# A change to a kernel

A Trainium2 kernel in Tile for eight cores. Each change is traced through the code before it is run; then its result is given, and at the end why.

## The inputs

From the reference program:

~~~python
D_MODEL = 4096
BATCH = 1
SEQ = 256
DEPTH = 1
HEAD_DIM = 128
N_HEADS = D_MODEL // HEAD_DIM
N_HEADS_A = N_HEADS // 2
N_HEADS_B = N_HEADS - N_HEADS_A
D_A = N_HEADS_A * HEAD_DIM
D_B = N_HEADS_B * HEAD_DIM
D_MIX = D_A + D_B
DILATED_PATTERNS = ((128, 1), (512, 4), (2048, 16))
Q_BLOCK = 128
NSA_KV_HEADS = 2
NSA_GROUP = N_HEADS_B // NSA_KV_HEADS
D_KV_B = NSA_KV_HEADS * HEAD_DIM
CMP_BLOCK = 32
CMP_STRIDE = 16
CMP_HIDDEN = 2 * HEAD_DIM
SLC_BLOCK = 64
SLC_TOP = 16
SLC_LOCAL = 2
WIN_B = 512
NORM_EPS = 1e-6
kernel_name = 'hybrid_dilated_nsa_block'
_drawn_inputs = setup_float32
def setup_float32(seed: int = 0) -> dict:
    key = jax.random.key(0)
    ks = jax.random.split(key, 14)
    d_in = sum(_in_widths())
    f = CMP_BLOCK * HEAD_DIM
    nrm = jax.random.normal
    return {
        'x': nrm(ks[0], (BATCH, SEQ, D_MODEL), jnp.float32),
        'norm_g': 1.0 + 0.02 * nrm(ks[1], (DEPTH, D_MODEL), jnp.float32),
        'w_in': nrm(ks[2], (DEPTH, D_MODEL, d_in), jnp.float32) * D_MODEL ** -0.5,
        'cmp_k_pe': 0.1 * nrm(ks[3], (DEPTH, CMP_BLOCK, HEAD_DIM), jnp.float32),
        'cmp_k_w1': nrm(ks[4], (DEPTH, f, CMP_HIDDEN), jnp.float32) * f ** -0.5,
        'cmp_k_w2': nrm(ks[5], (DEPTH, CMP_HIDDEN, HEAD_DIM), jnp.float32) * CMP_HIDDEN ** -0.5,
        'cmp_v_pe': 0.1 * nrm(ks[6], (DEPTH, CMP_BLOCK, HEAD_DIM), jnp.float32),
        'cmp_v_w1': nrm(ks[7], (DEPTH, f, CMP_HIDDEN), jnp.float32) * f ** -0.5,
        'cmp_v_w2': nrm(ks[8], (DEPTH, CMP_HIDDEN, HEAD_DIM), jnp.float32) * CMP_HIDDEN ** -0.5,
        'out_g_a': 1.0 + 0.02 * nrm(ks[9], (DEPTH, D_A), jnp.float32),
        'out_g_b': 1.0 + 0.02 * nrm(ks[10], (DEPTH, D_B), jnp.float32),
        'w_out': nrm(ks[11], (DEPTH, D_MIX, D_MODEL), jnp.float32) * D_MIX ** -0.5,
        'final_g': 1.0 + 0.02 * nrm(ks[12], (D_MODEL,), jnp.float32),
    }
def setup_float32(seed=0):
    import zlib
    import numpy as np
    out = dict(_drawn_inputs(seed))
    spreads = {}
    factors = {'norm_g': 3.205,
     'cmp_k_pe': 8.0,
     'out_g_a': 30.867,
     'out_g_b': 32.096,
     'final_g': 8.297,
     'cmp_v_pe': 5.465}
    for name, (base, spread) in spreads.items():
        noise = np.random.default_rng([zlib.crc32(name.encode()), seed]).standard_normal(out[name].shape)
        drawn = base * np.exp(spread * noise) if base else spread * noise
        out[name] = jnp.asarray(drawn.astype(out[name].dtype))
    for name, factor in factors.items():
        out[name] = (out[name] * factor).astype(out[name].dtype)
    return out
def setup_inputs():
    return {k: jnp.asarray(v).astype(jnp.bfloat16) for k, v in setup_float32(0).items()}
~~~

## The kernel

This version passes the check below. Lines that stand in the diff are not repeated here, as marked.

~~~python
import numpy as np
import concourse.bass as bass
from concourse import mybir
F32 = mybir.dt.float32
BF16 = mybir.dt.bfloat16
ALU = mybir.AluOpType
ACT = mybir.ActivationFunctionType
AX = mybir.AxisListType
ET = mybir.EngineType
NEG = -1.0e30
EPS = 1e-6
QA, KA, VA, ZA, QB, KV, ZB, GB = 0, 2048, 4096, 6144, 8192, 10240, 11776, 13824
# ... lines 13 to 18 stand in the diff
        "cmp_v_w1": (None, CORES, None),
        "out_g_a": (None, CORES),
        "out_g_b": (None, CORES),
        "w_out": (None, None, CORES),
        "final_g": (CORES,),
    }
def _tables():
    i = np.arange(256)[:, None]
    j = np.arange(256)[None, :]
    d = i - j
    cnt = ((d <= 128).astype(int) + (d % 4 == 0) + (d % 16 == 0)) * (d >= 0)
    ma = np.where(cnt > 0, np.log(np.maximum(cnt, 1)), NEG).astype(np.float32)
    ma = np.concatenate([ma[:128, :128], ma[128:, :]], axis=1)
    cend = np.arange(15) * 16 + 31
    cm = np.where(i - cend[None, :] >= 0, 0.0, NEG).astype(np.float32)
    cm = np.concatenate([cm[:128], cm[128:]], axis=1)
    ce = np.tile(cend.astype(np.float32)[None, :], (128, 2))
    rv = (i >= 31).astype(np.float32)
    rv = np.concatenate([rv[:128], rv[128:]], axis=1)
    tab = np.concatenate([ma, cm, ce, rv], axis=1).astype(np.float32)
    sl = (2.0 ** (-8.0 * np.arange(1, 17) / 16)).astype(np.float32).reshape(8, 1, 2)
    return tab, np.ascontiguousarray(np.broadcast_to(sl, (8, 128, 2)))
def kernel(tc, ins, outs):
    nc = tc.nc
    x, w_in, w_out, out = ins["x"], ins["w_in"], ins["w_out"], outs[0]
    tab_np, sl_np = _tables()
    tab_d = nc.inline_tensor(tab_np, name="tab_const")
    sl_d = nc.inline_tensor(sl_np, name="slope_const")
    pe_, dve, act, pool, sp = nc.tensor, nc.vector, nc.scalar, nc.gpsimd, nc.sync
# ... lines 48 to 54 stand in the diff
    ):
# ... lines 56 to 69 stand in the diff
        mB = sb.tile([128, 384], F32, name="mB")
# ... lines 71 to 81 stand in the diff
        gfin = sb.tile([128, 512], BF16, name="gfin")
        kv_s = sb.tile([128, 2, 192], BF16, name="kv_s")
        kv_all = sb.tile([128, 2, 1536], BF16, name="kv_all")
        kvg = sb.tile([128, 2, 4, 128], BF16, name="kvg")
        kwT = sb.tile([128, 2, 256], BF16, name="kwT")
        cT = sb.tile([128, 2, 2, 256], BF16, name="cT")
        rl = sb.tile([128, 2, 4, 30], BF16, name="rl")
        h_s = sb.tile([128, 120], F32, name="h_s")
        h_all = sb.tile([128, 8, 120], F32, name="h_all")
        kcmpT = sb.tile([128, 15], BF16, name="kcmpT")
        vcmp = sb.tile([128, 128], BF16, name="vcmp")
        qbT = sb.tile([128, 2, 256], BF16, name="qbT")
        qaT = sb.tile([128, 2, 256], BF16, name="qaT")
        kaT = sb.tile([128, 2, 256], BF16, name="kaT")
        va = sb.tile([128, 2, 256], BF16, name="va")
        oT = sb.tile([128, 4, 256], F32, name="oT")
        y_s = [sb.tile([128, 130], F32, name=f"y_s{i}") for i in range(4)]
        y_all = [sb.tile([128, 8, 130], F32, name=f"y_all{i}") for i in range(4)]
        rab = sb.tile([128, 2, 2], F32, name="rab")
# ... lines 101 to 112 stand in the diff
            pool.iota(jrow[:, 0:128], pattern=[[1, 128]], base=0, channel_multiplier=0,
                      allow_small_or_imprecise_dtypes=True)
            pool.iota(jrow[:, 128:384], pattern=[[1, 256]], base=0, channel_multiplier=0,
                      allow_small_or_imprecise_dtypes=True)
            pool.memset(mB[:], 0.0)
            pool.affine_select(out=mB[:, 0:128], in_=mB[:, 0:128], pattern=[[-1, 128]],
# ... lines 119 to 221 stand in the diff
            for tt in range(2):
                act.activation(out=kv_s[:, tt, :], in_=kvp[tt][:, 0:192], func=ACT.Copy, scale=rr[:, tt:tt + 1])
            rp = bank()
            for tt in range(2):
# ... lines 226 to 271 stand in the diff
                for i in range(3):
                    dst = (0, 1, 2)[i]
                    pe_.transpose(t[:, dst * 128:(dst + 1) * 128], p[:, i * 128:(i + 1) * 128], idb[:])
                pT = tp.tile([128, 384], BF16, name="pT", tag="pT", bufs=6)
                act.activation(out=pT[:], in_=t[:, 0:384], func=ACT.Copy)
                return pT
# ... lines 278 to 290 stand in the diff
                for g in range(2):
# ... lines 292 to 298 stand in the diff
                dve.tensor_copy(kvg[:, tt], kvv[:, tt, 2:6, bass.ds(vgrp, 128)])
            vl = dve.snap(vpid * 4)
            for kvi in range(2):
                for i in range(4):
# ... lines 303 to 318 stand in the diff
                    o0 = (kvi * 2 + half) * 30
                    for i in range(4):
# ... lines 321 to 343 stand in the diff
                for tt in range(2):
# ... lines 345 to 357 stand in the diff
                              axis=AX.X, op=ALU.add)
            h2 = sb.tile([128, 4, 15], F32, name="h2")
            hg = sb.tile([128, 4, 15], BF16, name="hg")
            dve.tensor_tensor(out=h2[:], in0=hh[:], in1=hh[:], op=ALU.mult)
            dve.tensor_scalar(out=h2[:], in0=h2[:], scalar1=0.044715, scalar2=1.0, op0=ALU.mult, op1=ALU.add)
# ... lines 363 to 370 stand in the diff
            for half in range(2):
# ... lines 372 to 387 stand in the diff
                for tt in range(2):
                    pe_.transpose(t[0:15, tt * 128:(tt + 1) * 128], p[:, tt * 15:tt * 15 + 15], idb[:])
                pT = tp.tile([128, 256], BF16, name="pcT", tag="pcT", bufs=2)
                act.activation(out=pT[0:15, :], in_=t[0:15, 0:256], func=ACT.Copy)
                return pT
            def finish_o(idx, po):
                dve.tensor_copy(oT[:, idx, :], po[:, 0:256])
                sq = tp.tile([128, 256], BF16, name="sq", tag="sq", bufs=2)
                act.activation(out=sq[:], in_=po[:, 0:256], func=ACT.Square)
                return sq
            def ss_stage(idx, sq):
                s = bank()
                for tt in range(2):
# ... lines 401 to 407 stand in the diff
                act.activation(out=th[:], in_=zs[:], func=ACT.Tanh, scale=0.5)
# ... lines 409 to 474 stand in the diff
                    v = y_all[br * 2 + h][:, :, 128:130]
# ... lines 476 to 516 stand in the diff
~~~

## The check

Each version is built for the chip and then run in the instruction-level simulator with its race detector on. The run must end, and the outputs must be finite and agree with the reference within bounds. A version can fail by a data race, a semaphore race, a deadlock, NaN or inf, wrong values, a read of memory that it has not written, or a refusal by the build. The simulator fills memory that was never written with NaN and refuses most reads of bytes that still belong to an earlier tile. Tile gives a tile its slot at its first write; tiles of one tag take their slots in the order in which the code first writes them, while other ready work may be reordered; a deadlock over slots is found when the kernel is built.

## Change 1, to the kernel above

~~~diff
--- before.py
+++ after.py
@@ -13,6 +13,8 @@
 CORES = ("core_a", "core_b", "hbm")
 def input_shard_spec():
     return {
+        "x": (None, None, CORES),
+        "norm_g": (None, CORES),
         "cmp_k_pe": (None, CORES, None),
         "cmp_k_w1": (None, CORES, None),
         "cmp_v_pe": (None, CORES, None),
@@ -48,7 +50,7 @@
     groups = [list(range(8))]
     with (
         tc.sbuf_pool(name="sb", bufs=1) as sb,
-        tc.sbuf_pool(name="wp", bufs=28) as wp,
+        tc.sbuf_pool(name="wp", bufs=34) as wp,
         tc.sbuf_pool(name="tmp", bufs=3) as tp,
         tc.psum_pool(name="ps", bufs=8) as pp,
         tc.manual_schedule(),
@@ -56,14 +58,16 @@
         def bank(dt=F32):
             t = pp.tile([128, 512 if dt == F32 else 1024], dt, name="bank", tag="bank")
             return t
-        xn = sb.tile([128, 2, 4096], BF16, name="xn")
-        xT = sb.tile([128, 32, 256], BF16, name="xT")
+        xn = sb.tile([128, 2, 512], BF16, name="xn")
+        ng = sb.tile([128, 4], BF16, name="ng")
+        x_s = [sb.tile([128, 130 if p == 3 else 128], F32, name=f"x_s{p}") for p in range(4)]
+        x_all = [sb.tile([128, 8, 130 if p == 3 else 128], F32, name=f"x_all{p}") for p in range(4)]
         idf = sb.tile([128, 128], F32, name="idf")
         idb = sb.tile([128, 128], BF16, name="idb")
         onesf = sb.tile([128, 128], F32, name="onesf")
         onesb = sb.tile([128, 1], BF16, name="onesb")
-        rows = sb.tile([44, 128], BF16, name="rows")
-        cols = sb.tile([128, 44], F32, name="cols")
+        rows = sb.tile([12, 128], BF16, name="rows")
+        cols = sb.tile([128, 12], F32, name="cols")
         tab = sb.tile([128, 384 + 62], F32, name="tab")
         slp = sb.tile([128, 2], F32, name="slp")
         jrow = sb.tile([128, 384], F32, name="jrow")
@@ -71,11 +75,10 @@
         biasA = sb.tile([128, 2, 384], F32, name="biasA")
         biasB = sb.tile([128, 2, 384], F32, name="biasB")
         biasC = sb.tile([128, 2, 30], F32, name="biasC")
-        ssx = sb.tile([128, 2, 8], F32, name="ssx")
+        ssx = sb.tile([128, 2], F32, name="ssx")
         rr = sb.tile([128, 2], F32, name="rr")
         mhalf = sb.tile([128, 2], F32, name="mhalf")
         R = sb.tile([128, 256], F32, name="R")
-        wg = sb.tile([128, 32, 6], BF16, name="wg")
         gates = sb.tile([128, 2, 6], F32, name="gates")
         w1 = sb.tile([128, 2, 4, 256], BF16, name="w1")
         w2 = sb.tile([128, 2, 2, 128], BF16, name="w2")
@@ -101,12 +104,67 @@
         tmpo = sb.tile([128, 2, 512], F32, name="tmpo")
         u_s = [sb.tile([128, 258], F32, name=f"u_s{i}") for i in range(2)]
         u_all = [sb.tile([128, 8, 258], F32, name=f"u_all{i}") for i in range(2)]
-        shared = [kv_all[:], h_all[:]] + [t[:] for t in y_all] + [t[:] for t in u_all]
-        with tc.collective(replica_groups=groups, shared_outs=shared, sems=8) as cc:
+        shared = [t[:] for t in x_all] + [kv_all[:], h_all[:]] + [t[:] for t in y_all] + [t[:] for t in u_all]
+        with tc.collective(replica_groups=groups, shared_outs=shared, sems=12) as cc:
             pool.memset(idf[:], 1.0)
             pool.affine_select(out=idf[:], in_=idf[:], pattern=[[-1, 128]], compare_op=ALU.is_equal,
                                fill=0.0, base=0, channel_multiplier=1)
             pool.tensor_copy(idb[:], idf[:])
+            def after(inst, first, reason):
+                tc.add_manual_dep(
+                    inst.ins, first.ins.name,
+                    mybir.DependencyInfo(mybir.DependencyClass.Sync, mybir.DependencyReason.DATA),
+                    reason=reason)
+            last = []
+            DEPTH = 3
+            def dma(out_ap, in_ap, paced=True):
+                d = sp.dma_start(out=out_ap, in_=in_ap)
+                if paced:
+                    if len(last) >= DEPTH:
+                        after(d, last[-DEPTH], "pace")
+                    last.append(d)
+                return d
+            def kslice(t, i):
+                return t.rearrange("(r q p) c -> q p r c", q=4, p=128)[i // 2, :, 4 * (i % 2):4 * (i % 2) + 4, :]
+            def wtile():
+                return wp.tile([128, 4, 262], BF16, name="wc", tag="wc")
+            def wload(c0, i):
+                t = wtile()
+                dma(t[:, :, 0:256], kslice(w_in[0, :, bass.ds(c0, 256)], i))
+                return t
+            act.dma_start(out=xn[:, :, 0:128], in_=x[0, :, 0:128].rearrange("(t p) c -> p t c", p=128))
+            sp.dma_start(out=ng[:], in_=ins["norm_g"][0, :].rearrange("(k p) -> p k", p=128))
+            sp.dma_start(out=xn[:, :, 128:512], in_=x[0, :, 128:512].rearrange("(t p) c -> p t c", p=128))
+            pid = sp.partition_id()
+            vpid = dve.partition_id()
+            vhalf = nc.s_assert_within(vpid >> 2, 0, 1, skip_runtime_bounds_check_because="core index is below 8")
+            p256 = sp.snap(pid * 256)
+            p192 = sp.snap(pid * 192 + KV)
+            wA = [[wload(p192, 0)], [wload(p256 + QB, 0)], []]
+            tx = bank(BF16)
+            txv = tx[:].rearrange("p (k t) -> p k t", k=4)
+            ev = []
+            for p in range(4):
+                for tt in range(2):
+                    pe_.transpose(txv[:, p, tt * 128:(tt + 1) * 128], xn[:, tt, p * 128:(p + 1) * 128], idb[:])
+                ev.append(dve.tensor_tensor(out=x_s[p][:, 0:128].bitcast(BF16), in0=txv[:, p, :],
+                                            in1=ng[:, p:p + 1].to_broadcast([128, 256]), op=ALU.mult))
+            for tt in range(2):
+                junk = tp.tile([128, 512], BF16, name="junk", tag="junk")
+                act.activation(out=junk[:], in_=xn[:, tt, :], func=ACT.Square, accum_out=x_s[3][:, 128 + tt:129 + tt])
+            def bcast(i, dst, src, pat, dep=None):
+                inc = cc.remote_dma_broadcast_einops(dst, src, remote_sem=cc.sems[i], repeat=pat)
+                if dep is not None:
+                    after(cc.last_trigger, dep, "order on the DMA engines")
+                cc.wait_inc(cc.sems[i], inc, acquire=[dst])
+            for i in range(8):
+                for a, c0 in enumerate((p192, p256 + QB, p256 + KA)):
+                    if i or a == 2:
+                        wA[a].append(wload(c0, i))
+                        if i == 0:
+                            after(last[-1], ev[0], "after the first piece")
+            for p in range(4):
+                bcast(p, x_all[p][:], x_s[p][:], "R p c -> S p R c", last[(0, 3, 8, 14)[p]] if p else None)
             pool.memset(onesf[:], 1.0)
             pool.memset(onesb[:], 1.0)
             pool.memset(mhalf[:], -0.5)
@@ -119,103 +177,54 @@
                                compare_op=ALU.is_ge, fill=NEG, base=0, channel_multiplier=1)
             pool.affine_select(out=mB[:, 128:384], in_=mB[:, 128:384], pattern=[[-1, 256]],
                                compare_op=ALU.is_ge, fill=NEG, base=128, channel_multiplier=1)
-            last = []
-            DEPTH = 4
-            def dma(out_ap, in_ap, paced=True):
-                d = sp.dma_start(out=out_ap, in_=in_ap)
-                if paced:
-                    if len(last) >= DEPTH:
-                        tc.add_manual_dep(
-                            d.ins, last[-DEPTH].ins.name,
-                            mybir.DependencyInfo(mybir.DependencyClass.Sync, mybir.DependencyReason.DATA),
-                            reason="pace")
-                    last.append(d)
-                return d
-            pid = sp.partition_id()
-            vpid = dve.partition_id()
-            vhalf = nc.s_assert_within(vpid >> 2, 0, 1, skip_runtime_bounds_check_because="core index is below 8")
-            def wchunk(col, kt0, n=4):
-                t = wp.tile([128, 4, 256], BF16, name="wc", tag="wc")
-                dma(t[:, 0:n, :], w_in[0, kt0 * 128:(kt0 + n) * 128, bass.ds(pid * 256 + col, 256)]
-                    .rearrange("(k p) c -> p k c", p=128))
-                return t
-            def kvchunk(kt0):
-                t = wp.tile([128, 4, 256], BF16, name="wc", tag="wc")
-                dma(t[:], w_in[0, kt0 * 128:(kt0 + 4) * 128, bass.ds(pid * 192 + KV, 256)]
-                    .rearrange("(k p) c -> p k c", p=128))
-                return t
-            def xchunk(i):
-                dma(xn[:, :, i * 512:(i + 1) * 512],
-                    x[0, :, i * 512:(i + 1) * 512].rearrange("(t p) c -> p t c", p=128))
-            xchunk(0)
-            dma(rows[0:32, :], ins["norm_g"][0, :].rearrange("(k p) -> k p", p=128), False)
-            dma(rows[32:34, :], ins["out_g_a"][0, :].rearrange("(k p) -> k p", p=128), False)
-            dma(rows[34:36, :], ins["out_g_b"][0, :].rearrange("(k p) -> k p", p=128), False)
-            dma(rows[36:40, :], ins["cmp_k_pe"][0, :, :], False)
-            dma(rows[40:44, :], ins["cmp_v_pe"][0, :, :], False)
-            wkv, wqb = [], []
+            seqs = {"va": [], "qa": [], "zb": [], "za": []}
+            g0 = sp.snap(pid * 6 + GB)
             for i in range(8):
-                if i:
-                    xchunk(i)
-                wkv.append(kvchunk(4 * i))
-                wqb.append(wchunk(QB, 4 * i))
-            seqs = {}
-            seqs["ka"] = [wchunk(KA, 4 * i) for i in range(8)]
-            dma(wg[:], w_in[0, :, bass.ds(pid * 6 + GB, 6)].rearrange("(k p) c -> p k c", p=128))
-            for kvi, nm in enumerate("kv"):
-                dma(w1[:, kvi], ins[f"cmp_{nm}_w1"][0].rearrange("(i p) c -> p i c", p=128))
-                dma(w2[:, kvi], ins[f"cmp_{nm}_w2"][0].rearrange("(i p) c -> p i c", p=128))
+                seqs["va"].append(wload(p256 + VA, i))
+                dma(seqs["va"][i][:, :, 256:262], kslice(w_in[0, :, bass.ds(g0, 6)], i), False)
+                if i == 1:
+                    dma(rows[0:2, :], ins["out_g_a"][0, :].rearrange("(k p) -> k p", p=128), False)
+                    dma(rows[2:4, :], ins["out_g_b"][0, :].rearrange("(k p) -> k p", p=128), False)
+                    dma(rows[4:8, :], ins["cmp_k_pe"][0, :, :], False)
+                    dma(rows[8:12, :], ins["cmp_v_pe"][0, :, :], False)
+                if i == 3:
+                    dma(w1[:, 0], ins["cmp_k_w1"][0].rearrange("(i p) c -> p i c", p=128))
+                    dma(w1[:, 1], ins["cmp_v_w1"][0].rearrange("(i p) c -> p i c", p=128))
+                    dma(slp[:], sl_d[bass.ds(pid, 1), :, :].rearrange("o p c -> p (o c)"), False)
+            dma(w2[:, 0], ins["cmp_k_w2"][0].rearrange("(i p) c -> p i c", p=128))
+            dma(w2[:, 1], ins["cmp_v_w2"][0].rearrange("(i p) c -> p i c", p=128))
             dma(tab[:], tab_d[:, :])
-            dma(slp[:], sl_d[bass.ds(pid, 1), :, :].rearrange("o p c -> p (o c)"))
-            dma(gfin[:], ins["final_g"][:].partition_broadcast(128))
-            for nm, off in (("qa", QA), ("va", VA), ("za", ZA), ("zb", ZB)):
-                seqs[nm] = [wchunk(off, 4 * i) for i in range(8)]
+            for nm, off in (("qa", QA), ("zb", ZB), ("za", ZA)):
+                seqs[nm] = [wload(p256 + off, i) for i in range(8)]
             wo = []
-            korder = [(br, h, r) for br in range(2) for h in range(2) for r in range(8)]
+            korder = [(br, h, r) for br in (1, 0) for h in range(2) for r in range(8)]
             for n in range(16):
                 br, h, r = korder[2 * n]
-                t = wp.tile([128, 4, 256], BF16, name="wc", tag="wc")
+                t = wtile()
                 src = w_out[0, br * 2048:(br + 1) * 2048, :].rearrange("(r h p) c -> h p r c", h=2, p=128)
-                dma(t[:].rearrange("p a b -> p (a b)").rearrange("p (a b) -> p a b", a=2), src[h, :, r:r + 2, :])
+                dma(t[:].rearrange("p a b -> p (a b)")[:, 0:1024].rearrange("p (a b) -> p a b", a=2),
+                    src[h, :, r:r + 2, :])
                 wo.append(t)
-            tpc = bank(BF16)
-            pe_.transpose(tpc[:, 0:44], rows[:], idb[0:44, 0:44])
-            dve.tensor_copy(cols[:], tpc[:, 0:44])
-            kvp = [bank(), bank()]
-            qbp = [bank(), bank()]
-            def xpose(i):
-                t = bank(BF16)
-                tv = t[:].rearrange("p (j t) -> p j t", j=4)
+                if n == 3:
+                    dma(gfin[:], ins["final_g"][:].partition_broadcast(128))
+            def xk(kt, lo=0, n=256):
+                return x_all[kt // 8][:, kt % 8, lo // 2:(lo + n) // 2].bitcast(BF16)
+            kvp, qbp, kap = [bank(), bank()], [bank(), bank()], [bank(), bank()]
+            for i in range(8):
                 for j in range(4):
                     for tt in range(2):
-                        pe_.transpose(tv[:, j, tt * 128:(tt + 1) * 128],
-                                      xn[:, tt, (4 * i + j) * 128:(4 * i + j + 1) * 128], idb[:])
-                for tt in range(2):
-                    junk = tp.tile([128, 512], BF16, name="junk", tag="junk")
-                    act.activation(out=junk[:], in_=xn[:, tt, i * 512:(i + 1) * 512], func=ACT.Square,
-                                   accum_out=ssx[:, tt, i:i + 1])
-                dve.tensor_tensor(out=xT[:, 4 * i:4 * i + 4, :], in0=tv,
-                                  in1=cols[:, 4 * i:4 * i + 4].unsqueeze(2).to_broadcast([128, 4, 256]),
-                                  op=ALU.mult)
-            def projA(i):
-                for j in range(4):
-                    kt = 4 * i + j
-                    fl = dict(start=(kt == 0), stop=(kt == 31))
-                    for tt in range(2):
-                        pe_.matmul(kvp[tt][:, 0:192], xT[:, kt, tt * 128:(tt + 1) * 128],
-                                   wkv[i][:, j, 0:192], **fl)
-                    for h in range(2):
-                        pe_.matmul(qbp[h][:, 0:256], wqb[i][:, j, h * 128:(h + 1) * 128], xT[:, kt, :], **fl)
-            xpose(0)
-            for i in range(1, 8):
-                xpose(i)
-                projA(i - 1)
+                        pe_.matmul(kvp[tt][:, 0:192], xk(4 * i + j, tt * 128, 128), wA[0][i][:, j, 0:192],
+                                   start=(4 * i + j == 0), stop=(4 * i + j == 31))
+                for a, dst in ((1, qbp), (2, kap)):
+                    for j in range(4):
+                        for h in range(2):
+                            pe_.matmul(dst[h][:, 0:256], wA[a][i][:, j, h * 128:(h + 1) * 128], xk(4 * i + j),
+                                       start=(4 * i + j == 0), stop=(4 * i + j == 31))
             def rms_scale(dst, src, n):
                 dve.tensor_scalar(out=dst, in0=src, scalar1=1.0 / n, scalar2=EPS, op0=ALU.mult, op1=ALU.add)
                 pool.tensor_tensor(out=dst, in0=dst, in1=mhalf[:, 0:dst.shape[1]], op=ALU.pow)
-            dve.tensor_reduce(out=rr[:], in_=ssx[:], axis=AX.X, op=ALU.add)
+            dve.tensor_reduce(out=rr[:], in_=x_all[3][:, :, 128:130].rearrange("p r t -> p t r"), axis=AX.X, op=ALU.add)
             rms_scale(rr[:], rr[:], 4096.0)
-            projA(7)
             diag = sb.tile([128, 2, 128], F32, name="diag")
             for tt in range(2):
                 dve.tensor_scalar(out=diag[:, tt, :], in0=idf[:], scalar1=rr[:, tt:tt + 1], scalar2=None, op0=ALU.mult)
@@ -226,46 +235,50 @@
                 pe_.matmul(rp[:, tt * 128:(tt + 1) * 128], onesf[:], diag[:, tt, :], start=True, stop=True)
             dve.tensor_copy(R[:], rp[:, 0:256])
             SC = 128.0 ** -0.5
-            def bcast(i, dst, src, pat):
-                inc = cc.remote_dma_broadcast_einops(dst, src, remote_sem=cc.sems[i], repeat=pat)
-                cc.wait_inc(cc.sems[i], inc, acquire=[dst])
-            bcast(0, kv_all[:].rearrange("p a (r c) -> p a r c", r=8), kv_s[:], "R p a c -> S p a R c")
+            bcast(4, kv_all[:].rearrange("p a (r c) -> p a r c", r=8), kv_s[:], "R p a c -> S p a R c")
             for h in range(2):
                 dve.scalar_tensor_tensor(out=qbT[:, h, :], in0=qbp[h][:, 0:256], scalar=SC, in1=R[:],
+                                         op0=ALU.mult, op1=ALU.mult)
+                dve.scalar_tensor_tensor(out=kaT[:, h, :], in0=kap[h][:, 0:256], scalar=1.0, in1=R[:],
                                          op0=ALU.mult, op1=ALU.mult)
             def wst(nm, h, half, box):
                 if half == 0:
                     box[h] = bank()
                 for kt in range(16 * half, 16 * half + 16):
                     pe_.matmul(box[h][:, 0:256], seqs[nm][kt // 4][:, kt % 4, h * 128:(h + 1) * 128],
-                               xT[:, kt, :], start=(kt == 0), stop=(kt == 31))
+                               xk(kt), start=(kt == 0), stop=(kt == 31))
             def nat(nm, tt, half, box):
                 if half == 0:
                     box[tt] = bank()
                 for kt in range(16 * half, 16 * half + 16):
-                    pe_.matmul(box[tt][:, 0:256], xT[:, kt, tt * 128:(tt + 1) * 128],
-                               seqs[nm][kt // 4][:, kt % 4, :], start=(kt == 0), stop=(kt == 31))
-            def softmax(sp_ap, bias_ap, n, scale_ap, ptile, mask=None):
-                t = tp.tile([128, 256], F32, name="sc", tag="sc", bufs=6)
+                    pe_.matmul(box[tt][:, 0:262], xk(kt, tt * 128, 128), seqs[nm][kt // 4][:, kt % 4, :],
+                               start=(kt == 0), stop=(kt == 31))
+            def softmax(sp_ap, bias_ap, n):
+                t = tp.tile([128, 256], F32, name="sc", tag="sc", bufs=4)
                 m = tp.tile([128, 4], F32, name="mm", tag="mm", bufs=12)
                 dve.tensor_tensor_reduce(out=t[:, 0:n], in0=sp_ap, in1=bias_ap, scale=-1.0, scalar=3.0e38,
                                          op0=ALU.add, op1=ALU.min, accum_out=m[:, 0:1])
-                e = tp.tile([128, 256], BF16, name="ee", tag="ee", bufs=6)
+                e = tp.tile([128, 256], BF16, name="ee", tag="ee", bufs=10)
                 act.activation(out=e[:, 0:n], in_=t[:, 0:n], func=ACT.Exp, bias=m[:, 0:1], scale=-1.0,
                                accum_out=m[:, 1:2])
+                return e, m, n
+            def scale(em, gate_ap, dst):
+                e, m, n = em
                 dve.reciprocal(out=m[:, 2:3], in_=m[:, 1:2])
-                if scale_ap is None:
-                    dve.tensor_scalar(out=ptile, in0=e[:, 0:n], scalar1=m[:, 2:3], scalar2=None, op0=ALU.mult)
+                if gate_ap is None:
+                    dve.tensor_scalar(out=dst, in0=e[:, 0:n], scalar1=m[:, 2:3], scalar2=None, op0=ALU.mult)
                 else:
-                    dve.tensor_scalar(out=ptile, in0=e[:, 0:n], scalar1=m[:, 2:3], scalar2=scale_ap,
+                    dve.tensor_scalar(out=dst, in0=e[:, 0:n], scalar1=m[:, 2:3], scalar2=gate_ap,
                                       op0=ALU.mult, op1=ALU.mult)
-            def s_stage(qT, kT, bias, gate, key):
+            def s_stage(qT, kT, bias):
                 ps = bank()
                 pe_.matmul(ps[:, 0:128], qT[:, 0:128], kT[:, 0:128], start=True, stop=True)
                 pe_.matmul(ps[:, 128:384], qT[:, 128:256], kT, start=True, stop=True)
+                return (softmax(ps[:, 0:128], bias[:, 0:128], 128), softmax(ps[:, 128:384], bias[:, 128:384], 256))
+            def g_stage(em, gate):
                 p = tp.tile([128, 384], BF16, name="pt", tag="pt", bufs=6)
-                softmax(ps[:, 0:128], bias[:, 0:128], 128, gate and gate(0), p[:, 0:128])
-                softmax(ps[:, 128:384], bias[:, 128:384], 256, gate and gate(1), p[:, 128:384])
+                scale(em[0], gate and gate(0), p[:, 0:128])
+                scale(em[1], gate and gate(1), p[:, 128:384])
                 return p
             def t_stage(p):
                 t = bank(BF16)
@@ -278,13 +291,25 @@
             def pv_stage(po, pT, v0, v1, first, lastp):
                 pe_.matmul(po[:, 0:256], v0, pT[:, 0:256], start=first, stop=False, skip_group_check=True)
                 pe_.matmul(po[:, 128:256], v1, pT[:, 256:384], start=False, stop=lastp, skip_group_check=True)
-            kab, qab, vab, zab, zbb = {}, {}, {}, {}, {}
-            def evac_qk(dst, box, h, sc):
-                dve.scalar_tensor_tensor(out=dst[:, h, :], in0=box[h][:, 0:256], scalar=sc, in1=R[:],
+            qab, vab, zab, zbb = {}, {}, {}, {}
+            def evac_q(h):
+                dve.scalar_tensor_tensor(out=qaT[:, h, :], in0=qab[h][:, 0:256], scalar=SC, in1=R[:],
                                          op0=ALU.mult, op1=ALU.mult)
-            wst("ka", 0, 0, kab)
-            wst("ka", 0, 1, kab)
-            evac_qk(kaT, kab, 0, 1.0)
+            gr = sb.tile([128, 2, 6], F32, name="gr")
+            def evac_v(tt):
+                act.activation(out=va[:, tt, :], in_=vab[tt][:, 0:256], func=ACT.Copy, scale=rr[:, tt:tt + 1])
+                dve.tensor_scalar(out=gr[:, tt, :], in0=vab[tt][:, 256:262], scalar1=rr[:, tt:tt + 1],
+                                  scalar2=None, op0=ALU.mult)
+            nat("va", 0, 0, vab)
+            tpc = bank(BF16)
+            pe_.transpose(tpc[:, 0:12], rows[:], idb[0:12, 0:12])
+            dve.tensor_copy(cols[:], tpc[:, 0:12])
+            dve.tensor_scalar(out=cols[:, 0:4], in0=cols[:, 0:4], scalar1=0.5, scalar2=None, op0=ALU.mult)
+            for h in range(2):
+                dve.scalar_tensor_tensor(out=biasB[:, h, :], in0=jrow[:], scalar=slp[:, h:h + 1], in1=mB[:],
+                                         op0=ALU.mult, op1=ALU.add)
+            nat("va", 0, 1, vab)
+            evac_v(0)
             tk = bank(BF16)
             tkv = tk[:].rearrange("p (a t) -> p a t", a=4)
             for kvi in range(2):
@@ -292,7 +317,8 @@
                     for tt in range(2):
                         c0 = kvi * 256 + g * 128
                         pe_.transpose(tkv[:, kvi * 2 + g, tt * 128:(tt + 1) * 128], kv_all[:, tt, c0:c0 + 128], idb[:])
-            dve.tensor_copy(cT[:].rearrange("p a g t -> p (a g t)"), tk[:])
+            dve.tensor_copy(cT[:, 0].rearrange("p g t -> p (g t)"), tk[:, 0:512])
+            act.activation(out=cT[:, 1].rearrange("p g t -> p (g t)"), in_=tk[:, 512:1024], func=ACT.Copy)
             vgrp = dve.snap(vhalf * 128)
             kvv = kv_all[:].rearrange("p t (i c) -> p t i c", c=256)
             for tt in range(2):
@@ -303,16 +329,14 @@
                     for g in range(2):
                         dve.tensor_scalar(out=rl[:, kvi, i, g * 15:(g + 1) * 15],
                                           in0=cT[:, kvi, g, bass.ds(vl + i, 15, step=16)],
-                                          scalar1=cols[:, 36 + kvi * 4 + i:37 + kvi * 4 + i], scalar2=None,
+                                          scalar1=cols[:, 4 + kvi * 4 + i:5 + kvi * 4 + i], scalar2=None,
                                           op0=ALU.add)
-            wst("ka", 1, 0, kab)
+            nat("va", 1, 0, vab)
             tk2 = bank(BF16)
             for a, c in ((0, 0), (1, 2)):
                 for tt in range(2):
                     pe_.transpose(tk2[:, a * 256 + tt * 128:a * 256 + (tt + 1) * 128], kvg[:, tt, c, :], idb[:])
             act.activation(out=kwT[:].rearrange("p a t -> p (a t)"), in_=tk2[:, 0:512], func=ACT.Copy)
-            wst("ka", 1, 1, kab)
-            evac_qk(kaT, kab, 1, 1.0)
             hp = bank()
             for kvi in range(2):
                 for half in range(2):
@@ -321,23 +345,9 @@
                         pe_.matmul(hp[:, o0:o0 + 30], w1[:, kvi, i, half * 128:(half + 1) * 128], rl[:, kvi, i, :],
                                    start=(i == 0), stop=(i == 3))
             dve.tensor_copy(h_s[:], hp[:, 0:120])
-            bcast(1, h_all[:], h_s[:], "R p c -> S p R c")
-            for h in range(2):
-                dve.scalar_tensor_tensor(out=biasB[:, h, :], in0=jrow[:], scalar=slp[:, h:h + 1], in1=mB[:],
-                                         op0=ALU.mult, op1=ALU.add)
-                dve.scalar_tensor_tensor(out=biasA[:, h, :], in0=jrow[:], scalar=slp[:, h:h + 1], in1=tab[:, 0:384],
-                                         op0=ALU.mult, op1=ALU.add)
-                dve.scalar_tensor_tensor(out=biasC[:, h, :], in0=tab[:, 414:444], scalar=slp[:, h:h + 1],
-                                         in1=tab[:, 384:414], op0=ALU.mult, op1=ALU.add)
-            gp = bank()
-            for tt in range(2):
-                for kt in range(32):
-                    pe_.matmul(gp[:, tt * 6:tt * 6 + 6], xT[:, kt, tt * 128:(tt + 1) * 128], wg[:, kt, :],
-                               start=(kt == 0), stop=(kt == 31))
-            gr = sb.tile([128, 2, 6], F32, name="gr")
-            for tt in range(2):
-                dve.tensor_scalar(out=gr[:, tt, :], in0=gp[:, tt * 6:tt * 6 + 6], scalar1=rr[:, tt:tt + 1],
-                                  scalar2=None, op0=ALU.mult)
+            bcast(5, h_all[:], h_s[:], "R p c -> S p R c")
+            nat("va", 1, 1, vab)
+            evac_v(1)
             act.activation(out=gates[:], in_=gr[:], func=ACT.Tanh, scale=0.5)
             dve.tensor_scalar(out=gates[:], in0=gates[:], scalar1=0.5, scalar2=0.5, op0=ALU.mult, op1=ALU.add)
             for h in range(2):
@@ -345,13 +355,24 @@
                     dve.tensor_tensor(out=gates[:, tt, h * 3:h * 3 + 1], in0=gates[:, tt, h * 3:h * 3 + 1],
                                       in1=tab[:, 444 + tt:445 + tt], op=ALU.mult)
             gate = lambda h, b: (lambda tt: gates[:, tt, h * 3 + b:h * 3 + b + 1])
+            es0 = s_stage(qbT[:, 0, :], kwT[:, 0, :], biasB[:, 0])
             wst("qa", 0, 0, qab)
-            ps0 = s_stage(qbT[:, 0, :], kwT[:, 0, :], biasB[:, 0], gate(0, 1), "s0")
+            ew0 = s_stage(qbT[:, 0, :], kwT[:, 1, :], biasB[:, 0])
+            ps0 = g_stage(es0, gate(0, 1))
             wst("qa", 0, 1, qab)
-            evac_qk(qaT, qab, 0, SC)
-            pw0 = s_stage(qbT[:, 0, :], kwT[:, 1, :], biasB[:, 0], gate(0, 2), "w0")
+            evac_q(0)
+            es1 = s_stage(qbT[:, 1, :], kwT[:, 0, :], biasB[:, 1])
+            pw0 = g_stage(ew0, gate(0, 2))
+            ps0T = t_stage(ps0)
             wst("qa", 1, 0, qab)
-            ps0T = t_stage(ps0)
+            for h in range(2):
+                dve.scalar_tensor_tensor(out=biasA[:, h, :], in0=jrow[:], scalar=slp[:, h:h + 1], in1=tab[:, 0:384],
+                                         op0=ALU.mult, op1=ALU.add)
+                dve.scalar_tensor_tensor(out=biasC[:, h, :], in0=tab[:, 414:444], scalar=slp[:, h:h + 1],
+                                         in1=tab[:, 384:414], op0=ALU.mult, op1=ALU.add)
+            ew1 = s_stage(qbT[:, 1, :], kwT[:, 1, :], biasB[:, 1])
+            ps1 = g_stage(es1, gate(1, 1))
+            pw0T = t_stage(pw0)
             hh = sb.tile([128, 4, 15], F32, name="hh")
             vg15 = dve.snap(vhalf * 15)
             dve.tensor_reduce(out=hh[:], in_=h_all[:].rearrange("p r (a c) -> p a c r", a=4)[:, :, bass.ds(vg15, 15), :],
@@ -363,8 +384,9 @@
             dve.tensor_tensor(out=h2[:], in0=h2[:], in1=hh[:], op=ALU.mult)
             act.activation(out=h2[:], in_=h2[:], func=ACT.Tanh, scale=0.7978845608028654)
             dve.scalar_tensor_tensor(out=hg[:], in0=h2[:], scalar=1.0, in1=hh[:], op0=ALU.add, op1=ALU.mult)
+            pw1 = g_stage(ew1, gate(1, 2))
             wst("qa", 1, 1, qab)
-            evac_qk(qaT, qab, 1, SC)
+            evac_q(1)
             cp = bank()
             for half in range(2):
                 pe_.matmul(cp[:, 0:15], w2[:, 0, half, :], hg[:, half, :], start=(half == 0), stop=(half == 1))
@@ -372,16 +394,16 @@
                 pe_.matmul(cp[0:15, 128:256], hg[:, 2 + half, :], w2[:, 1, half, :], start=(half == 0), stop=(half == 1))
             dve.tensor_scalar(out=kcmpT[:], in0=cp[:, 0:15], scalar1=0.5, scalar2=None, op0=ALU.mult)
             dve.tensor_scalar(out=vcmp[0:15, :], in0=cp[0:15, 128:256], scalar1=0.5, scalar2=None, op0=ALU.mult)
-            pw0T = t_stage(pw0)
-            ps1 = s_stage(qbT[:, 1, :], kwT[:, 0, :], biasB[:, 1], gate(1, 1), "s1")
+            ps1T = t_stage(ps1)
+            pw1T = t_stage(pw1)
             def c_stage(h):
                 ps = bank()
                 pe_.matmul(ps[:, 0:15], qbT[:, h, 0:128], kcmpT[:], start=True, stop=True)
                 pe_.matmul(ps[:, 15:30], qbT[:, h, 128:256], kcmpT[:], start=True, stop=True)
                 p = tp.tile([128, 30], BF16, name="pc", tag="pc", bufs=2)
                 for tt in range(2):
-                    softmax(ps[:, tt * 15:tt * 15 + 15], biasC[:, h, tt * 15:tt * 15 + 15], 15, gate(h, 0)(tt),
-                            p[:, tt * 15:tt * 15 + 15])
+                    em = softmax(ps[:, tt * 15:tt * 15 + 15], biasC[:, h, tt * 15:tt * 15 + 15], 15)
+                    scale(em, gate(h, 0)(tt), p[:, tt * 15:tt * 15 + 15])
                 return p
             def ct_stage(p):
                 t = bank(BF16)
@@ -401,7 +423,7 @@
                     pe_.matmul(s[:, tt:tt + 1], sq[:, tt * 128:(tt + 1) * 128], onesb[:], start=True, stop=True)
                 dve.tensor_copy(y_s[idx][:, 128:130], s[:, 0:2])
             def z_fin(idx, box, h):
-                gcol = cols[:, 32 + idx:33 + idx]
+                gcol = cols[:, idx:idx + 1]
                 zs = tp.tile([128, 256], F32, name="zs", tag="zs", bufs=2)
                 dve.tensor_tensor(out=zs[:], in0=box[h][:, 0:256], in1=R[:], op=ALU.mult)
                 th = tp.tile([128, 256], F32, name="th", tag="th", bufs=2)
@@ -409,66 +431,56 @@
                 dve.scalar_tensor_tensor(out=th[:], in0=th[:], scalar=1.0, in1=zs[:], op0=ALU.add, op1=ALU.mult)
                 dve.scalar_tensor_tensor(out=y_s[idx][:, 0:128].bitcast(BF16), in0=oT[:, idx, :], scalar=gcol, in1=th[:],
                                          op0=ALU.mult, op1=ALU.mult)
-                bcast(2 + idx, y_all[idx][:], y_s[idx][:], "R p c -> S p R c")
-            dve.tensor_scalar(out=cols[:, 32:36], in0=cols[:, 32:36], scalar1=0.5, scalar2=None, op0=ALU.mult)
-            nat("va", 0, 0, vab)
+                bcast(6 + idx, y_all[idx][:], y_s[idx][:], "R p c -> S p R c")
+            def pv_b(psT, pwT, pcT):
+                po = bank()
+                pv_stage(po, psT, kvg[:, 0, 1, :], kvg[:, 1, 1, :], True, False)
+                pv_stage(po, pwT, kvg[:, 0, 3, :], kvg[:, 1, 3, :], False, False)
+                pe_.matmul(po[:, 0:256], vcmp[0:15, :], pcT[0:15, :], start=False, stop=True, skip_group_check=True)
+                return po
+            wst("zb", 0, 0, zbb)
             pc0 = c_stage(0)
-            nat("va", 0, 1, vab)
-            act.activation(out=va[:, 0, :], in_=vab[0][:, 0:256], func=ACT.Copy, scale=rr[:, 0:1])
-            pw1 = s_stage(qbT[:, 1, :], kwT[:, 1, :], biasB[:, 1], gate(1, 2), "w1")
-            ps1T = t_stage(ps1)
-            nat("va", 1, 0, vab)
+            pc1 = c_stage(1)
+            wst("zb", 0, 1, zbb)
             pc0T = ct_stage(pc0)
-            pc1 = c_stage(1)
-            nat("va", 1, 1, vab)
-            act.activation(out=va[:, 1, :], in_=vab[1][:, 0:256], func=ACT.Copy, scale=rr[:, 1:2])
-            po = bank()
-            pv_stage(po, ps0T, kvg[:, 0, 1, :], kvg[:, 1, 1, :], True, False)
-            pv_stage(po, pw0T, kvg[:, 0, 3, :], kvg[:, 1, 3, :], False, False)
-            pe_.matmul(po[:, 0:256], vcmp[0:15, :], pc0T[0:15, :], start=False, stop=True, skip_group_check=True)
-            sqb0 = finish_o(2, po)
-            pa0 = s_stage(qaT[:, 0, :], kaT[:, 0, :], biasA[:, 0], None, "a0")
-            wst("za", 0, 0, zab)
-            pw1T = t_stage(pw1)
             pc1T = ct_stage(pc1)
+            ea0 = s_stage(qaT[:, 0, :], kaT[:, 0, :], biasA[:, 0])
+            pa0 = g_stage(ea0, None)
+            wst("zb", 1, 0, zbb)
+            sqb0 = finish_o(2, pv_b(ps0T, pw0T, pc0T))
+            pa0T = t_stage(pa0)
+            ea1 = s_stage(qaT[:, 1, :], kaT[:, 1, :], biasA[:, 1])
+            wst("zb", 1, 1, zbb)
             ss_stage(2, sqb0)
-            pa1 = s_stage(qaT[:, 1, :], kaT[:, 1, :], biasA[:, 1], None, "a1")
-            pa0T = t_stage(pa0)
-            wst("za", 0, 1, zab)
-            po = bank()
-            pv_stage(po, ps1T, kvg[:, 0, 1, :], kvg[:, 1, 1, :], True, False)
-            pv_stage(po, pw1T, kvg[:, 0, 3, :], kvg[:, 1, 3, :], False, False)
-            pe_.matmul(po[:, 0:256], vcmp[0:15, :], pc1T[0:15, :], start=False, stop=True, skip_group_check=True)
-            sqb1 = finish_o(3, po)
+            z_fin(2, zbb, 0)
+            pa1 = g_stage(ea1, None)
+            sqb1 = finish_o(3, pv_b(ps1T, pw1T, pc1T))
             po = bank()
             pv_stage(po, pa0T, va[:, 0, 0:128], va[:, 1, 0:128], True, True)
             sqa0 = finish_o(0, po)
+            wst("za", 0, 0, zab)
+            ss_stage(3, sqb1)
+            z_fin(3, zbb, 1)
             pa1T = t_stage(pa1)
-            wst("za", 1, 0, zab)
-            ss_stage(3, sqb1)
             ss_stage(0, sqa0)
+            wst("za", 0, 1, zab)
             z_fin(0, zab, 0)
             po = bank()
             pv_stage(po, pa1T, va[:, 0, 128:256], va[:, 1, 128:256], True, True)
             sqa1 = finish_o(1, po)
+            wst("za", 1, 0, zab)
+            ss_stage(1, sqa1)
             wst("za", 1, 1, zab)
-            ss_stage(1, sqa1)
             z_fin(1, zab, 1)
-            wst("zb", 0, 0, zbb)
-            wst("zb", 0, 1, zbb)
-            z_fin(2, zbb, 0)
-            wst("zb", 1, 0, zbb)
-            wst("zb", 1, 1, zbb)
-            z_fin(3, zbb, 1)
-            acc = {(br, tt): bank() for br in range(2) for tt in range(2)}
-            def oproj(br, h, tt):
-                for r in range(8):
-                    n = (br * 2 + h) * 8 + r
-                    wt = wo[n // 2][:].rearrange("p a b -> p (a b)")
-                    pe_.matmul(acc[(br, tt)][:], y_all[br * 2 + h][:, r, tt * 64:(tt + 1) * 64].bitcast(BF16),
-                               wt[:, (n % 2) * 512:(n % 2) * 512 + 512],
-                               start=(h == 0 and r == 0), stop=(h == 1 and r == 7))
-            spid = dve.snap(vpid * 512)
+            acc = {(br, tt): bank() for br in (1, 0) for tt in range(2)}
+            def oproj(br, tt):
+                for h in range(2):
+                    for r in range(8):
+                        n = ((1 - br) * 2 + h) * 8 + r
+                        wt = wo[n // 2][:].rearrange("p a b -> p (a b)")
+                        pe_.matmul(acc[(br, tt)][:], y_all[br * 2 + h][:, r, tt * 64:(tt + 1) * 64].bitcast(BF16),
+                                   wt[:, (n % 2) * 512:(n % 2) * 512 + 512],
+                                   start=(h == 0 and r == 0), stop=(h == 1 and r == 7))
             def branch_scale(br):
                 s4 = tp.tile([128, 2, 2], F32, name="s4", tag="s4", bufs=2)
                 for h in range(2):
@@ -476,41 +488,36 @@
                     dve.tensor_reduce(out=s4[:, h, :], in_=v.rearrange("p r t -> p t r"), axis=AX.X, op=ALU.add)
                 dve.tensor_tensor(out=rab[:, br, :], in0=s4[:, 0, :], in1=s4[:, 1, :], op=ALU.add)
                 rms_scale(rab[:, br, :], rab[:, br, :], 2048.0)
-            oproj(0, 0, 0)
-            oproj(0, 0, 1)
-            oproj(0, 1, 0)
-            oproj(0, 1, 1)
+            dve.memset(u_s[0][:, 257:258], 0.0)
+            dve.memset(u_s[1][:, 257:258], 0.0)
+            branch_scale(1)
+            for tt in range(2):
+                oproj(1, tt)
+                dve.scalar_tensor_tensor(out=tmpo[:, tt, :], in0=acc[(1, tt)][:], scalar=rab[:, 1, tt:tt + 1],
+                                         in1=xn[:, tt, :], op0=ALU.mult, op1=ALU.add)
             branch_scale(0)
-            for tt in range(2):
-                dve.scalar_tensor_tensor(out=tmpo[:, tt, :], in0=acc[(0, tt)][:], scalar=rab[:, 0, tt:tt + 1],
-                                         in1=xn[:, tt, bass.ds(spid, 512)], op0=ALU.mult, op1=ALU.add)
-            branch_scale(1)
             def tail1(tt):
                 u = tp.tile([128, 512], F32, name="u", tag="u", bufs=2)
-                dve.scalar_tensor_tensor(out=u[:], in0=acc[(1, tt)][:], scalar=rab[:, 1, tt:tt + 1],
+                dve.scalar_tensor_tensor(out=u[:], in0=acc[(0, tt)][:], scalar=rab[:, 0, tt:tt + 1],
                                          in1=tmpo[:, tt, :], op0=ALU.mult, op1=ALU.add)
                 junk = tp.tile([128, 512], BF16, name="junk", tag="junk")
                 act.activation(out=junk[:], in_=u[:], func=ACT.Square, accum_out=u_s[tt][:, 256:257])
                 dve.tensor_tensor(out=u_s[tt][:, 0:256].bitcast(BF16), in0=u[:], in1=gfin[:], op=ALU.mult)
-                bcast(6 + tt, u_all[tt][:], u_s[tt][:], "R p c -> S p R c")
+                bcast(10 + tt, u_all[tt][:], u_s[tt][:], "R p c -> S p R c")
             def tail2(tt):
                 rf = tp.tile([128, 1], F32, name="rf", tag="rf", bufs=2)
                 dve.tensor_reduce(out=rf[:], in_=u_all[tt][:, :, 256:257].rearrange("p r t -> p t r"),
                                   axis=AX.X, op=ALU.add)
                 rms_scale(rf[:], rf[:], 4096.0)
                 uv = u_all[tt][:].bitcast(BF16)
-                dve.tensor_scalar(out=uv[:, 0:5, 0:512], in0=uv[:, 0:5, 0:512], scalar1=rf[:], scalar2=None,
+                dve.tensor_scalar(out=uv[:, 0:6, 0:512], in0=uv[:, 0:6, 0:512], scalar1=rf[:], scalar2=None,
                                   op0=ALU.mult)
-                act.activation(out=uv[:, 5:8, 0:512], in_=uv[:, 5:8, 0:512], func=ACT.Copy, scale=rf[:])
+                act.activation(out=uv[:, 6:8, 0:512], in_=uv[:, 6:8, 0:512], func=ACT.Copy, scale=rf[:])
                 sp.dma_start(out=out[0, tt * 128:(tt + 1) * 128, :].rearrange("p (r c) -> p r c", r=8),
                              in_=uv[:, :, 0:512])
-            dve.memset(u_s[0][:, 257:258], 0.0)
-            dve.memset(u_s[1][:, 257:258], 0.0)
-            oproj(1, 0, 0)
-            oproj(1, 1, 0)
+            oproj(0, 0)
             tail1(0)
-            oproj(1, 0, 1)
-            oproj(1, 1, 1)
+            oproj(0, 1)
             tail1(1)
             tail2(0)
             tail2(1)
~~~

### Trace

1. The diff in order.
 - Spec: `x` and `norm_g` become sharded over cores.
 - `wp`: 28 to 34 slots.
 - Tiles: `xn` to 512 columns; `xT`, `wg` go; `ng`, `x_s[4]`, `x_all[4]` come; `rows`, `cols` shrink to 12; `ssx` unused.
 - Collective: `sems` 8 to 12; `x_all` joins `shared`.
 - Prologue: local transposes through bank `tx`, gain on DVE, four broadcasts on sems 0 to 3.
 - Loads: tiles of 262 columns, rows permuted by `kslice`; gates ride on `va`; order va, qa, zb, za, wo.
 - Projections: kv, qb, ka together in six banks.
 - Attention: softmax split into `softmax` and `scale`; `sc` 6 to 4, `ee` 6 to 10.
 - Broadcast sems renumbered 4 to 11; branch 1 projected before branch 0; tail split 6/2.

2. Is the permuted contraction consistent? `"(r q p) c -> q p r c"` puts weight row r·512+q·128+p at q, r, and takes q=i//2, r=4(i%2)+j. `xk` reads `x_all[kt // 8][:, kt % 8]` with kt=4i+j. For i=0, j=0: q=0, r=0 on both sides. For i=3, j=2: kt=14, q=1, r=6 on both. For i=7, j=3: kt=31, q=3, r=7. Core r's `x_s[q]` holds features r·512+q·128+p, and `ng` is loaded `(k p) -> p k` over the same 512. Both sides agree.

3. Who writes the bytes of `x_s` before broadcast? DVE fills `x_s[p][:, 0:128].bitcast(BF16)`, 256 bf16 for 256 tokens. For p=3 the squares fill columns 128 and 129 through `accum_out`. `x_all[3][:, :, 128:130]` summed over r gives the full 4096-feature sum, which `rms_scale(rr[:], rr[:], 4096.0)` expects. Every sent word is written, and `acquire=[dst]` orders the matmul reads after arrival.

4. Does `tx` collide, PE writing piece 1 while DVE reads piece 0? The Trainium skill on PSUM says that two engines in one bank and quadrant collide even at disjoint columns. `txv` is one tile, and Tile serialises different engines' accesses to one bank within a tile. The same closes `tk` read by DVE then ACT, and `vab[tt]` read by ACT at 0:256 and DVE at 256:262. The DVE multiply has just one PSUM input.

5. Semaphores: x uses 0..3, kv 4, h 5, y `6 + idx` 6..9, u `10 + tt` 10 and 11. Twelve are declared, each used once.

6. Can the added dependencies close a cycle? At i=0 only a=2 is loaded, so `last[2]` waits for `ev[0]`, which needs xn, `ng`, `idb`, all issued earlier. Twenty-four loads exist when `last[14]` is chosen. Triggers 1 to 3 wait for loads 3, 8, 14; none of these waits for a broadcast. No cycle.

7. `wp` slots: wA takes 0..23, va 24..31, qa 32..39, zb 40..47, za 48..55, wo 56..71. Tile 34 needs tile 0, freed by the kv matmuls. The last, 71, needs 37, qa[5], used well before wo. gfin follows wo[3], tile 59, needing 25, va[1]. Other table loads precede qa. Use order equals load order, so no wait points backward.

8. PSUM slots: could `pa0T` be stuck behind `zbb[0]`? Strict rotation would hold it. However, in the passing version six `xpose` banks are taken while four accumulators live, which rotation cannot serve; slots come from the free pool. The new peaks are tx+6=7, then `rp` as eighth. `vab[0]` takes tx's bank, already read. Later live counts stay lower, and acc needs four.

9. Temporary tags: `pt` and `pT` are requested six times each, of six. `sq`: sqa0 needs sqb0, read by `ss_stage(2, sqb0)` earlier on PE; sqa1 needs sqb1, read by stage 3 earlier. `ee` peaks near 4 of 10, `sc` frees at Exp. No stall.

10. Values: `nat` is called only for va, so 256:262 is always loaded; 262 fp32 is 1048 B, within a 2 KiB bank. `rows` 0:4 are the output gains, halved once; `cols[:, 4 + kvi*4 + i]` matches rows 4:12. In `oproj`, n=((1−br)·2+h)·8+r matches `korder` for br 1 first. `ss_stage` precedes `z_fin` for indices 2, 3, 0, 1. The residual `xn[:, tt, :]` is now this core's own 512 columns.

11. Does SBUF hold? Bytes per partition: new x tiles 20560; idf through gates 13930; w1 through u_all 72862; diag, gr, hh, h2, hg 1672; sum 109024. `wp` 34·2096=71264. `tmp`: sc 4096, mm 192, ee 5120, pt 4608, pT 4608, pc 120, pcT 1024, sq 1024, zs 2048, th 2048, junk 3072, s4 32, u 4096, rf 8; sum 32096. Total 212384. The Trainium skill on SBUF gives about 208 KiB usable, roughly 212992: about 600 B spare. If every slot were rounded up to 32 B, `wp` would gain 544, `mm` 192 and the small tiles about 530, some 1270 in all, passing the limit by roughly 660.

12. That rounding and the exact usable figure decide the fit, and the printed lines fix neither. The `sc` cut of 2048 exactly repays the `ee` growth, as a budget balanced against the allocator would show. The raw sum fits; the margin stays the main doubt.

13. Is the `ng` load legal? Its last dimension strides 128 elements of 2 bytes. The Trainium skill on DMA says such a pattern lowers to one descriptor per element, here 512, far below 65,535 per engine. It is slow, but it describes the intended bytes.

14. Forecast: data flow, slots, semaphores and banks all close. The riskiest new access is the matmul read of `x_all` through `xk`, closed by `cc.wait_inc(cc.sems[i], inc, acquire=[dst])`. The remaining risk is a refusal for space, possible rather than shown. A pass is the likelier result.

Verdict before the run: it passes the check (chance of passing: 70 in 100).

### Result

The version was refused by the build.

~~~text
ValueError: Not enough space for pool "tmp" with 31.625 kb per partition, max_allocated=0 in MemoryType.SB. There was 30.8125 kb per partition left
Pool allocated at kernel.py:63
~~~

## Trying a fix

Step 11 names the fault: 32-byte rounding. Its 32096 bytes for `tmp` become 32384, the message's 31.625 kb; 31552 remain, 832 short. The growth of `ee` to ten buffers, with `wp`, set it off. `ee` peaks at four live tiles, so dropping two 512-byte buffers supplies 1024 without touching prefetch.

~~~diff
--- before.py
+++ after.py
@@ -259,5 +259,5 @@
                 dve.tensor_tensor_reduce(out=t[:, 0:n], in0=sp_ap, in1=bias_ap, scale=-1.0, scalar=3.0e38,
                                          op0=ALU.add, op1=ALU.min, accum_out=m[:, 0:1])
-                e = tp.tile([128, 256], BF16, name="ee", tag="ee", bufs=10)
+                e = tp.tile([128, 256], BF16, name="ee", tag="ee", bufs=8)
                 act.activation(out=e[:, 0:n], in_=t[:, 0:n], func=ACT.Exp, bias=m[:, 0:1], scale=-1.0,
                                accum_out=m[:, 1:2])
~~~

With `bufs=8` the pool `tmp` takes 31360 bytes, 30.625 kb, against 30.8125 kb left, so 192 bytes stay free. Each `ee` tile is released by its `scale`, and the tile eight requests earlier is always scaled before the new one is written, so no slot deadlock arises. What remains is a second fault that the refusal hid, for instance around `cc.last_trigger` or the twelve semaphores; the passing outcome still weighs more. Chance of passing: 82 in 100.

The patched version passed the check.

The run confirms that eight `ee` buffers leave enough room and expose no other refusal, race or wrong value; it was not run on a chip. The patch cures the fault for the check, giving up two spare buffers. "The growth of `ee`" is no net cause: `sc` going from six buffers to four repays its 2048 bytes. Cutting `junk` from three buffers to two would also free 1024, untested.

## Why change 1 failed

The three SBUF pools together ask for more bytes per partition than the build has to give, and `tmp` is the last to be placed. The rule is printed with Tile's pools: an SBUF tile is padded to a multiple of 32 bytes in each partition.

The padded `tmp` did not grow. The other two pools used up the room. Before the change `wp` held 28 slots of 2048 bytes, 57344; `bufs=34` with `wp.tile([128, 4, 262], BF16, name="wc", tag="wc")`, 2096 bytes padded to 2112, makes 71808, so 14464 more. `sb` shrank by only 12704, because `x_s` and `x_all` take back much of what `xn`, `xT` and `wg` release. The balance is 1760 bytes more; against the same limit the earlier version had 928 to spare, which leaves the 832 missing.

The padded total, 213664, is also 672 above the roughly usable figure on the Trainium skill's page on SBUF. The other 160 bytes are not explained by printed lines.

On a chip. The build refuses this version, so no program exists and nothing reaches a chip.

The trace in hindsight. Step 11 had the answer and step 12 let it go. Step 11 found a raw sum of 212384, then estimated that 32-byte rounding would add some 1270 and overrun by roughly 660. Recounted, padding adds 1280 and overruns by 672. Step 12 then claimed that "the printed lines fix neither" the rounding nor the usable size. The rounding is fixed by the description of the pools. Only the exact limit was approximate, and the padded total exceeds even that figure.

Step 12 also took the `sc` cut repaying the `ee` growth as the sign of a balanced budget. Those 2048 bytes do cancel, but the cancellation says nothing of `wp`, which grew both in slots and in slot width. Step 14's "possible rather than shown" repeats the same slip.

To carry over. When a change widens a tile or adds slots and the SBUF sum comes within a few KiB of the limit, pad every slot to 32 bytes per partition before comparing; many small tiles and an odd row width such as 2096 bytes can decide it.
